# A change to a kernel

A Trainium2 kernel in raw Bass. Each change is traced through the code before it is run; then its result is given, and at the end why.

## The inputs

From the reference program:

~~~python
D_MODEL = 1024
BATCH = 1
SEQ = 256
DEPTH = 1
GDN_HEADS = 8
GDN_DK = 128
GDN_DV = 128
GDN_CONV = 4
GDN_CHUNK = 64
NSA_HEADS = 8
NSA_GROUPS = 2
NSA_DH = 128
CMP_BLOCK = 32
CMP_STRIDE = 16
CMP_HIDDEN = 256
SEL_BLOCK = 64
SEL_TOPN = 16
WINDOW = 512
NSA_Q_BLOCK = 32
FORCE_BONUS = 1000.0
REL_BUCKETS = 32
REL_MAX_DIST = 1024
FFN_HIDDEN = ((8 * D_MODEL + 3 * 256 - 1) // (3 * 256)) * 256
NORM_EPS = 1e-6
GDN_QK_W = GDN_HEADS * GDN_DK
GDN_V_W = GDN_HEADS * GDN_DV
NSA_W = NSA_HEADS * NSA_DH
NSA_KV_W = NSA_GROUPS * NSA_DH
IN_SPLITS = (GDN_QK_W, GDN_QK_W, GDN_V_W, GDN_V_W, GDN_HEADS, GDN_HEADS,
             NSA_W, 6 * NSA_KV_W, 3 * NSA_HEADS, 2 * D_MODEL)
IN_WIDTH = sum(IN_SPLITS)
kernel_name = "hybrid_gdn_nsa_gated_merge_swiglu"
_drawn_inputs = setup_inputs
def setup_inputs(seed: int = 0) -> dict:
    key = jax.random.key(seed)
    ks = jax.random.split(key, 21)
    L = DEPTH
    f32 = jnp.float32
    def nrm(k, shape, scale):
        return jax.random.normal(k, shape, f32) * scale
    dt = jnp.exp(jax.random.uniform(ks[5], (L, GDN_HEADS), f32, math.log(1e-3), math.log(1e-1)))
    return {
        "x": nrm(ks[0], (BATCH, SEQ, D_MODEL), 1.0),
        "norm1_w": 1.0 + nrm(ks[1], (L, D_MODEL), 0.02),
        "w_in": nrm(ks[2], (L, D_MODEL, IN_WIDTH), D_MODEL ** -0.5),
        "conv_w": nrm(ks[3], (L, GDN_CONV, 2 * GDN_QK_W + GDN_V_W), GDN_CONV ** -0.5),
        "a_log": jnp.log(jax.random.uniform(ks[4], (L, GDN_HEADS), f32, 1.0, 16.0)),
        "dt_bias": dt + jnp.log(-jnp.expm1(-dt)),
        "gdn_norm_w": 1.0 + nrm(ks[6], (L, GDN_DV), 0.02),
        "cmp_pe": nrm(ks[7], (L, 2, CMP_BLOCK, NSA_DH), 0.02),
        "cmp_w1": nrm(ks[8], (L, 2, CMP_BLOCK * NSA_DH, CMP_HIDDEN), (CMP_BLOCK * NSA_DH) ** -0.5),
        "cmp_w2": nrm(ks[9], (L, 2, CMP_HIDDEN, NSA_DH), CMP_HIDDEN ** -0.5),
        "q_norm_w": 1.0 + nrm(ks[10], (L, NSA_DH), 0.02),
        "k_norm_w": 1.0 + nrm(ks[11], (L, 3, NSA_DH), 0.02),
        "rel_bias": nrm(ks[12], (REL_BUCKETS, NSA_HEADS), 0.5),
        "w_proj_a": nrm(ks[13], (L, GDN_V_W, D_MODEL), GDN_V_W ** -0.5),
        "w_proj_b": nrm(ks[14], (L, NSA_W, D_MODEL), NSA_W ** -0.5),
        "w_out": nrm(ks[15], (L, D_MODEL, D_MODEL), D_MODEL ** -0.5),
        "norm2_w": 1.0 + nrm(ks[16], (L, D_MODEL), 0.02),
        "w_gate": nrm(ks[17], (L, D_MODEL, FFN_HIDDEN), D_MODEL ** -0.5),
        "w_up": nrm(ks[18], (L, D_MODEL, FFN_HIDDEN), D_MODEL ** -0.5),
        "w_down": nrm(ks[19], (L, FFN_HIDDEN, D_MODEL), FFN_HIDDEN ** -0.5),
    }
def setup_inputs(seed=0):
    import zlib
    import numpy as np
    out = dict(_drawn_inputs(seed))
    spreads = {}
    factors = {'norm1_w': 4.28,
     'gdn_norm_w': 8.0,
     'cmp_pe': 43.521,
     'q_norm_w': 8.0,
     'k_norm_w': 8.0,
     'norm2_w': 13.517,
     'rel_bias': 4.98}
    for name, (base, spread) in spreads.items():
        noise = np.random.default_rng([zlib.crc32(name.encode()), seed]).standard_normal(out[name].shape)
        drawn = base * np.exp(spread * noise) if base else spread * noise
        out[name] = jnp.asarray(drawn.astype(out[name].dtype))
    for name, factor in factors.items():
        out[name] = (out[name] * factor).astype(out[name].dtype)
    return out
~~~

## The kernel

This version passes the check below. Parts that the changes do not touch are left out, as marked.

~~~python
import math
from contextlib import ExitStack
import concourse.bass as bass
import numpy as np
from concourse import mybir
D_MODEL, SEQ = 1024, 256
HEADS, DH = 8, 128
GROUPS = 2
CMP_BLOCK, CMP_STRIDE, CMP_HIDDEN = 32, 16, 256
NCMP = SEQ // CMP_STRIDE - CMP_BLOCK // CMP_STRIDE + 1
CONV = 4
REL_BUCKETS, REL_MAX_DIST = 32, 1024
FFN = ((8 * D_MODEL + 3 * 256 - 1) // (3 * 256)) * 256
EPS = 1e-6
P = 128
TT = SEQ // P
KT = D_MODEL // P
CW = 256
LEVELS = int(math.log2(P))
NEG = -1e30
GQ, GK, GV, GZ = (i * D_MODEL for i in range(4))
GA = 4 * D_MODEL
NQ = GA + 2 * HEADS
NKV = NQ + D_MODEL
KV_W = GROUPS * DH
NGATE = NKV + 6 * KV_W
MGATE = NGATE + 3 * HEADS
NSMALL = 2 * HEADS + 3 * HEADS
# ... lines 29 to 45 left out
CHUNKS = weight_chunks()
AT = {k: n for n, k in enumerate(CHUNKS)}
# ... lines 48 to 84 left out
def hybrid_block(nc, x, norm1_w, w_in, conv_w, a_log, dt_bias, gdn_norm_w, cmp_pe, cmp_w1, cmp_w2,
# ... lines 86 to 90 left out
    with ctx:
        KB = 1024
# ... lines 93 to 100 left out
        def own(name, shape, dt=f32):
            n = int(np.prod(shape[1:])) * (1 if dt == u8 else 4)
            return at(name, take(n), shape, dt)
        NRAW, NSPL = 3, 2
        raw = [own(f"raw{i}", [P, KT, CW]) for i in range(NRAW)]
        w_hi = [own(f"w_hi{i}", [P, KT, CW], f32r) for i in range(NSPL)]
        w_lo = [own(f"w_lo{i}", [P, KT, CW], f32r) for i in range(NSPL)]
        h_hi, h_lo = own("h_hi", [P, KT, SEQ], f32r), own("h_lo", [P, KT, SEQ], f32r)
# ... lines 109 to 120 left out
        x_sb = ar(0, "x_sb", (P, TT, D_MODEL))
        xn_sb = ar(1, "xn_sb", (P, TT, D_MODEL))
# ... lines 123 to 132 left out
        gu = [ar(2, f"gu{i}", (P, SEQ), off=(2 + i) * KB) for i in range(2)]
# ... lines 134 to 158 left out
        wsm = at("wsm", sc_at + KB, [P, KT, NSMALL])
        wsm_hi = at("wsm_hi", pt_at, [P, KT, NSMALL], f32r)
        wsm_lo = at("wsm_lo", pt_at + 1280, [P, KT, NSMALL], f32r)
# ... lines 162 to 164 left out
        ident, upper, negmask = own("ident", [P, P]), own("upper", [P, P]), own("negmask", [P, P])
        vc = at("vc", cursor[0] - KB, [NCMP, GROUPS, DH])
        ones = own("ones", [P, 4])
        small_ch = ar(3, "small_ch", (NSMALL, SEQ))
# ... lines 169 to 174 left out
        bias_v = at("bias_v", pt_at + 2560, [HEADS, 384])
        cols_b = own("cols_b", [P, NROWS])
        small = own("small", [P, TT, NSMALL])
        rowvalid = own("rowvalid", [P, 1])
        par = own("par", [P, 2, HEADS])
        col = {n: own("c_" + n, [P, HEADS, TT]) for n in (
            "g", "gc", "gl", "eg", "beta", "hbeta", "nbeta", "kf", "rk", "rq", "rn", "ss", "of", "t0", "t1", "t2")}
        gates = own("gates", [P, TT, 3 * HEADS])
        ksum = own("ksum", [P, 8])
# ... lines 184 to 189 stand in the diff
        ps = [ctx.enter_context(nc.psum_tensor(f"ps{i}", [P, 512], f32)) for i in range(8)]
        stream_ps = ps[0:2]
        gdn_ps = ps[2:5]
        log_ps, pt_ps, pv_ps = ps[5], ps[6], ps[7]
        def sem(name):
# ... lines 195 to 200 stand in the diff
        bias_out, bias_in, bias_mm, bias_done = sem("bias_out"), sem("bias_in"), sem("bias_mm"), sem("bias_done")
        flip_ps = [ps[2], ps[3], ps[4], ps[6]]
        xres_in, out_done = sem("xres_in"), sem("out_done")
        ones_set, relb_set, d_init = sem("ones_set"), sem("relb_set"), sem("d_init")
        dve_step, act_step = sem("dve_step"), sem("act_step")
        pre_pe, pre_dve, pre_act = sem("pre_pe"), sem("pre_dve"), sem("pre_act")
        xss, xn_done = sem("xss"), sem("xn_done")
        tr_ready, h_hi_done, h_lo_done = sem("tr_ready"), sem("h_hi_done"), sem("h_lo_done")
        conv_acc, conv_th, conv_done, conv_sq, colsum = (sem(n) for n in (
            "conv_acc", "conv_th", "conv_done", "conv_sq", "colsum"))
        cols_ready, rk_ready, rq_ready, rn_ready = sem("cols_ready"), sem("rk_ready"), sem("rq_ready"), sem("rn_ready")
        g_mm = sem("g_mm")
        g_out = [sem(f"g_out{i}") for i in range(GRING)]
        et_ready, lvl0, kf_ready, ss_ready, on_ready = (sem(n) for n in (
            "et_ready", "lvl0", "kf_ready", "ss_ready", "on_ready"))
        small_raw, small_mm = sem("small_raw"), sem("small_mm")
        o_ready, of_ready, zt, zs_done = sem("o_ready"), sem("of_ready"), sem("zt"), sem("zs_done")
        nq_sq = sem("nq_sq")
        key_in, key_n = sem("key_in"), sem("key_n")
        flat_done = sem("flat_done")
        m_pe, m_out = sem("m_pe"), sem("m_out")
        hid_raw, hid_mm, hid_th, hid_done, pc_s, pc_e = (sem(n) for n in ("hid_raw", "hid_mm", "hid_th", "hid_done", "pc_s", "pc_e"))
        l_mm, s_done, e_done, p_done, t_mm, t_out, v_mm, v_out = (sem(n) for n in (
            "l_mm", "s_done", "e_done", "p_done", "t_mm", "t_out", "v_mm", "v_out"))
        ya_hi_done, ya_lo_done, yb_hi_done, yb_lo_done = (sem(n) for n in ("ya_hi_done", "ya_lo_done", "yb_hi_done", "yb_lo_done"))
        mg_done, pa_done, pb_read, mix_done, mix_hi_done, mix_lo_done = (sem(n) for n in (
            "mg_done", "pa_done", "pb_read", "mix_done", "mix_hi_done", "mix_lo_done"))
        x1_done, sg_done, gu_done, g_hi_done, g_lo_done, fin = (sem(n) for n in (
            "x1_done", "sg_done", "gu_done", "g_hi_done", "g_lo_done", "fin"))
        def wait_bank(eng, n):
            if n not in BANK_USE or BANK_USE[n] < 2:
                return
            m = BANK_USER[BANK_USE[n] - 2]
            kind, i = CHUNKS[m]
            if kind in COPIED:
                eng.wait_ge(copied, COPY_NO[m] + 1)
            elif kind in ("mga", "mgb"):
                eng.wait_ge(mg_done, i + 1 + (4 if kind == "mgb" else 0))
            else:
                eng.wait_ge({"gz": zs_done, "pa": pa_done, "pb": pb_read, "wo": x1_done, "gu": gu_done}[kind], i + 1)
# ... lines 241 to 261 left out
        def wait_use(eng, name, b):
            u = stage_use(name, b)
            eng.wait_ge(g_out[u % GRING], u // GRING + 1)
# ... lines 265 to 271 left out
            return pcol(name, b).unsqueeze(2).to_broadcast([P, 4, P])
        block = ctx.enter_context(nc.Block())
        @block.sync
        def _(sp):
# ... lines 276 to 281 stand in the diff
                for where, src in chunk_source(n):
                    r = raw[n % NRAW]
                    dst = r[:, :, where] if where is not None else r[:].rearrange("p k c -> p (k c)").rearrange("p (k c) -> p k c", k=2)
# ... lines 285 to 291 stand in the diff
                t, c = i // 2, i % 2
                sp.dma_start(out[0].rearrange("(t p) d -> p t d", p=P)[:, t, c * 512:(c + 1) * 512],
                             out_sb[:, t, c * 512:(c + 1) * 512]).then_inc(out_done, 16)
            sp.wait_ge(out_done, 64)
        @block.gpsimd
        def _(pool):
            nc.gpsimd.memset(ones[:], 1.0).then_inc(ones_set, 1)
            nc.gpsimd.memset(ones_sq[:], 1.0).then_inc(ones_set, 1)
            nc.gpsimd.memset(relb[:], 1.0).then_inc(relb_set, 1)
            pool.wait_ge(relb_set, 1)
            pool.dma_start(relb[0:REL_BUCKETS, :], rel_bias).then_inc(misc_in, 16)
            pool.dma_start(onehot[:], c_onehot).then_inc(misc_in, 16)
            pool.dma_start(cmp2[:], cmp_w2[0].rearrange("c (k p) d -> p c k d", p=P)).then_inc(misc_in, 16)
            pool.dma_start(rowvalid[:], c_rowvalid).then_inc(misc_in, 16)
# ... lines 306 to 312 stand in the diff
            pool.dma_start(levels[:], c_levels).then_inc(levels_in, 16)
            pool.wait_ge(conv_done, 12)
            pool.wait_ge(colsum, 8)
# ... lines 316 to 325 left out
        def _(act):
            count = [0]
            def link(ins):
                count[0] += 1
                ins.then_inc(act_step, 1)
                act.wait_ge(act_step, count[0])
            act.dma_start(rows_a[:], conv_w[0].rearrange("j (c p) -> (j c) p", p=P)).then_inc(vec_in, 16)
            act.dma_start(rows_b[ROW_N1:ROW_N1 + KT, :], norm1_w[0].rearrange("(k p) -> k p", p=P)).then_inc(vec_in, 16)
            act.dma_start(rows_b[ROW_N2:ROW_N2 + KT, :], norm2_w[0].rearrange("(k p) -> k p", p=P)).then_inc(vec_in, 16)
            act.dma_start(rows_b[ROW_GDN:ROW_GDN + 1, :], gdn_norm_w).then_inc(vec_in, 16)
# ... lines 336 to 365 stand in the diff
                link(nc.scalar.activation(col["t0"][:], col["t0"][:], ACT.Ln, bias=ones[:, 0:1]))
                act.wait_ge(misc_in, 96)
                nc.scalar.activation(par[:, 0, :], par[:, 0, :], ACT.Exp)
                nc.scalar.activation(col["beta"][:], small[:, :, HEADS:2 * HEADS].rearrange("p t h -> p h t"), ACT.Tanh, scale=0.5)
                nc.scalar.activation(gates[:], small[:, :, 2 * HEADS:], ACT.Tanh, scale=0.5).then_inc(pre_act, 1)
            def decay_factors():
                act.wait_ge(cols_ready, 2)
                nc.scalar.activation(col["eg"][:], col["gc"][:], ACT.Exp)
                nc.scalar.activation(col["kf"][:], col["gl"][:], ACT.Exp).then_inc(pre_act, 1)
            def evacuate(n):
# ... lines 376 to 381 left out
                if kind in ("gk", "gq", "gv"):
# ... lines 383 to 385 left out
                    else:
                        act.wait_ge(pre_dve, 1)
# ... lines 388 to 391 left out
                elif kind == "gz":
# ... lines 393 to 396 left out
                    nc.scalar.activation(gate_t[:], bank, ACT.Tanh, scale=0.5).then_inc(zt, 1)
                elif kind == "nq":
                    nc.scalar.activation(nqT[:, 2 * i:2 * i + 2, :], bank, ACT.Copy).then_inc(copied, 1)
# ... lines 400 to 402 left out
                    nc.scalar.activation(nsq[:], nqT[:, 2 * i:2 * i + 2, :], ACT.Square).then_inc(nq_sq, 1)
                elif kind in ("ks", "kw"):
                    j = 0 if kind == "ks" else 1
                    nc.scalar.activation(key_tok[:, j, :, :].rearrange("p a d -> p (a d)"), stream_ps[u % 2][:], ACT.Copy).then_inc(copied, 1)
                    act.wait_ge(copied, COPY_NO[n] + 1)
                    for q in range(4):
                        nc.scalar.activation(sc[j][:].rearrange("p a c -> p (a c)")[:, q * DH:(q + 1) * DH], key_tok[:, j, q, :], ACT.Square,
                                             accum_out=ksum[:, 4 * j + q:4 * j + q + 1]).then_inc(key_in, 1)
                elif kind in ("vs", "vw"):
                    dst = vs if kind == "vs" else vw
                    nc.scalar.activation(dst[:].rearrange("p t g d -> p (t g d)"), stream_ps[u % 2][:], ACT.Copy).then_inc(copied, 1)
                elif kind in ("kc", "vc"):
                    j = 0 if kind == "kc" else 1
                    nc.scalar.activation(cmp_raw[:, j, :, :], bank, ACT.Copy).then_inc(copied, 1)
# ... lines 417 to 452 left out
            def gdn(name):
                for b in range(NB):
# ... lines 455 to 471 left out
                    elif name == "v1":
                        act.wait_ge(g_mm, u + 1)
                        link(nc.scalar.activation(problems(AXb, b)[:, 1:4:2, :], b4[:, 0:2, :], ACT.Copy))
                        for hh in range(2):
                            h = 2 * b + hh
                            ins = nc.scalar.activation(problems(Db, b)[:, 2 * hh + 1, :], b4[:, 2 + hh, :], ACT.Copy,
                                                       scale=col["eg"][:, h, 1:2])
# ... lines 479 to 482 left out
                    elif name == "o1":
                        act.wait_ge(o_ready, b + 1)
                        for q in range(4):
                            ins = nc.scalar.activation(problems(kn, b)[:, q, :], problems(kT, b)[:, q, :], ACT.Square,
                                                       accum_out=pcol("ss", b)[:, q:q + 1]).then_inc(ss_ready, 1)
            def misc(m):
                if m in (TURN_KS, TURN_KW):
# ... lines 490 to 492 left out
                    nc.scalar.activation(dst, log_ps[:].rearrange("p (t g c) -> p t g c", t=TT, g=GROUPS), ACT.Copy,
                                         scale=wk[:, 1 + j:2 + j]).then_inc(m_out, 1)
                elif m == TURN_KC:
                    act.wait_ge(m_pe, m + 1)
                    nc.scalar.activation(kcT[:, :, 0:NCMP], log_ps[:, 0:32].rearrange("p (g c) -> p g c", g=GROUPS)[:, :, 0:NCMP],
                                         ACT.Copy, scale=wk[:, 0:1]).then_inc(m_out, 1)
                elif m == W2_V:
                    act.wait_ge(m_pe, m + 1)
                    nc.scalar.activation(vc[:].rearrange("p g d -> p (g d)"), log_ps[0:NCMP, 0:GROUPS * DH], ACT.Copy).then_inc(m_out, 1)
                elif m == LOGITS_C:
                    act.wait_ge(pc_s, 1)
                    nc.scalar.activation(pc[:], pc[:], ACT.Exp).then_inc(pc_e, 1)
                elif m >= TURN_PC:
                    act.wait_ge(m_pe, m + 1)
                    q = 4 * (m - TURN_PC)
                    nc.scalar.activation(pcT[:, q:q + 4, :], log_ps[0:NCMP, :].rearrange("p (a c) -> p a c", a=4), ACT.Copy).then_inc(m_out, 1)
            def hidden(c):
                act.wait_ge(hid_mm, c + 1)
                nc.scalar.activation(hid[:, c, :, :].rearrange("p a m -> p (a m)"), ps[7][:, 0:64], ACT.Tanh, scale=0.5).then_inc(hid_th, 1)
            def unit(i):
                if i < len(UNITS):
# ... lines 514 to 516 left out
                    for a in range(2):
                        nc.scalar.activation(sc[i % 3][:, a, 0:w], sc[i % 3][:, a, 0:w], ACT.Exp,
                                             bias=scol["nm"][:, 2 * (i % 3) + a:2 * (i % 3) + a + 1],
                                             accum_out=scol["se"][:, 2 * (i % 3) + a:2 * (i % 3) + a + 1]).then_inc(e_done, 1)
                if 2 <= i < len(UNITS) + 2:
# ... lines 522 to 527 left out
                    nc.scalar.activation(pt[j % 2][:, 0:nb, :], pt_ps[:].rearrange("p (a c) -> p a c", a=4)[:, 0:nb, :], ACT.Copy).then_inc(t_out, 1)
                if i >= 3:
# ... lines 530 to 532 left out
                    nc.scalar.activation(nqT[:, h, t * P:(t + 1) * P], pv_ps[:, 0:P], ACT.Copy).then_inc(v_out, 1)
            def second_norm():
                for k in range(KT):
                    act.wait_ge(tr_ready, 4 + k // 2 + 1)
                    nc.scalar.activation(h_hi[:, k, :], ps[2 + k // 2][:, (k % 2) * SEQ:(k % 2 + 1) * SEQ], ACT.Copy,
                                         scale=cols_b[:, ROW_N2 + k:ROW_N2 + k + 1]).then_inc(h_hi_done, 1)
            for n in range(len(CHUNKS) + 1):
# ... lines 540 to 546 stand in the diff
                        evacuate(n - 1)
                    if CHUNKS[n - 1] in LAST_OF_KIND:
                        evacuate_late(n - 1)
                    if n == AT["gu", 0]:
                        second_norm()
                    if n + 1 < len(CHUNKS):
                        split_hi(n + 1)
                    if conv_phase:
# ... lines 555 to 565 stand in the diff
                        nc.scalar.activation(ya_hi[:, 2 * b:2 * b + 2, :], zsT[:, 2 * b:2 * b + 2, :], ACT.Copy).then_inc(ya_hi_done, 1)
                for half in range(2):
                    for name in slot_stages(n, half):
                        gdn(name)
                    if n - 1 in (AT["cmpk", 3], AT["cmpv", 3]):
                        c = 0 if n - 1 == AT["cmpk", 3] else 1
                        if half == 0:
                            act.wait_ge(half_done, 2 * n)
                            nc.scalar.activation(hid_tok[:], ps[6][0:32, 0:CW], ACT.Copy).then_inc(hid_raw, 1)
# ... lines 575 to 583 left out
                if n == AT["mgb", 0]:
                    act.wait_ge(v_out, len(UNITS))
                    for b in range(NB):
                        nc.scalar.activation(yb_hi[:, 2 * b:2 * b + 2, :], nqT[:, 2 * b:2 * b + 2, :], ACT.Copy).then_inc(yb_hi_done, 1)
        @block.vector
        def _(dve):
            count = [0]
            def link(ins):
                count[0] += 1
                ins.then_inc(dve_step, 1)
                dve.wait_ge(dve_step, count[0])
            def split_lo(n):
                dve.wait_ge(raw_in[n % NRAW], 16 * loads_before(n))
                dve.wait_ge(hi_done, n + 1)
                nc.vector.tensor_tensor(w_lo[n % NSPL][:], raw[n % NRAW][:], w_hi[n % NSPL][:].bitcast(f32),
                                        ALU.subtract).then_inc(lo_done, 1)
            def rsqrt(y, xx, u, done=None):
                link(nc.vector.tensor_scalar(u.bitcast(i32), xx.bitcast(i32), 1, None, ALU.logical_shift_right))
                link(nc.vector.tensor_scalar(y.bitcast(i32), u.bitcast(i32), -1, 0x5F3759DF, ALU.mult, ALU.add))
                for k in range(3):
                    link(nc.vector.tensor_tensor(u, y, y, ALU.mult))
                    link(nc.vector.scalar_tensor_tensor(u, u, -0.5, xx, ALU.mult, ALU.mult))
                    last = nc.vector.scalar_tensor_tensor(y, u, 1.5, y, ALU.add, ALU.mult)
                    if done is None or k < 2:
                        link(last)
                    else:
                        last.then_inc(done, 1)
            def normalise(src, dst, norms_before):
                dve.wait_ge(xss, norms_before + TT)
                link(nc.vector.tensor_scalar(scol["x"][:, 2:4], scol["x"][:, 0:2], 1.0 / D_MODEL, EPS, ALU.mult, ALU.add))
                rsqrt(scol["x"][:, 4:6], scol["x"][:, 2:4], scol["x"][:, 6:8])
                for t in range(TT):
                    nc.vector.tensor_scalar(dst[:, t, :], src[:, t, :], scol["x"][:, 4 + t:5 + t], None, ALU.mult).then_inc(xn_done, 1)
            def h_low(before, row):
                for k in range(KT):
                    dve.wait_ge(h_hi_done, before + 2 * (k // 2) + 2)
                    nc.vector.scalar_tensor_tensor(h_lo[:, k, :], ps[2 + k // 2][:, (k % 2) * SEQ:(k % 2 + 1) * SEQ],
                                                   cols_b[:, row + k:row + k + 1], h_hi[:, k, :].bitcast(f32),
# ... lines 622 to 640 stand in the diff
                dve.wait_ge(misc_in, 96)
                a = small[:, :, 0:HEADS].rearrange("p t h -> p h t")
                link(nc.vector.tensor_tensor(col["t1"][:], a, par[:, 1, :].unsqueeze(2).to_broadcast([P, HEADS, TT]), ALU.add))
                link(nc.vector.tensor_scalar(col["t2"][:], col["t1"][:], -1.0, None, ALU.mult))
                nc.vector.tensor_tensor(col["t0"][:], col["t1"][:], col["t2"][:], ALU.min).then_inc(cols_ready, 1)
                link(nc.vector.tensor_scalar(col["t1"][:], col["t1"][:], 0.0, None, ALU.max))
                dve.wait_ge(pre_act, 2)
                link(nc.vector.tensor_tensor(col["t1"][:], col["t1"][:], col["t0"][:], ALU.add))
                link(nc.vector.scalar_tensor_tensor(col["g"][:], col["t1"][:], -1.0, par[:, 0, :].unsqueeze(2).to_broadcast([P, HEADS, TT]), ALU.mult, ALU.mult))
                link(nc.vector.tensor_scalar(col["beta"][:], col["beta"][:], 0.5, 0.5, ALU.mult, ALU.add))
                nc.vector.tensor_scalar(col["hbeta"][:], col["beta"][:], 0.5, None, ALU.mult)
                nc.vector.tensor_scalar(col["nbeta"][:], col["beta"][:], -1.0, None, ALU.mult)
                nc.vector.tensor_scalar(gates[:], gates[:], 0.5, 0.5, ALU.mult, ALU.add).then_inc(pre_dve, 1)
            def decay_factors():
                dve.wait_ge(pre_pe, 5)
                link(nc.vector.tensor_copy(col["gc"][:].rearrange("p h t -> p (h t)"), ps[7][:, 384:400]))
                nc.vector.tensor_tensor(col["gl"][:].rearrange("p h t -> p (h t)"), ps[7][:, 400:416],
                                        col["gc"][:].rearrange("p h t -> p (h t)"), ALU.subtract).then_inc(cols_ready, 1)
                dve.wait_ge(pre_act, 3)
                link(nc.vector.tensor_tensor(col["kf"][:, :, 1], col["beta"][:, :, 1], col["eg"][:, :, 1], ALU.mult))
# ... lines 661 to 675 left out
            def conv_finish(k):
# ... lines 677 to 679 left out
                nc.vector.scalar_tensor_tensor(dst, v(cth[k % 2]), 1.0, v(cacc[k % 2]), ALU.add, ALU.mult).then_inc(conv_done, 1)
# ... lines 681 to 770 left out
            def misc(m):
                if m == W2_K:
                    dve.wait_ge(m_pe, m + 1)
                    link(nc.vector.tensor_copy(kc[:].rearrange("p g d -> p (g d)"), log_ps[0:NCMP, 0:GROUPS * DH]))
                    for g in range(GROUPS):
                        link(nc.vector.tensor_tensor_reduce(sc[0][0:NCMP, 0, 0:DH], kc[:, g, :], kc[:, g, :], 1.0, 0.0, ALU.mult, ALU.add,
                                                            accum_out=scol["d"][0:NCMP, g:g + 1]))
# ... lines 778 to 801 left out
            def unit(i):
                if i < len(UNITS):
# ... lines 804 to 812 left out
                    nc.vector.tensor_reduce(scol["nm"][:, 2 * (i % 3):2 * (i % 3) + 2], s, AX.X, ALU.max, negate=True).then_inc(s_done, 1)
# ... lines 814 to 824 left out
            def evacuate(n):
# ... lines 826 to 830 left out
                if kind == "gz":
                    dve.wait_ge(zt, i + 1)
                    nc.vector.scalar_tensor_tensor(zsT[:, 2 * i:2 * i + 2, :], gate_t[:], 1.0, bank, ALU.add, ALU.mult).then_inc(zs_done, 1)
                elif kind == "pa":
                    dve.wait_ge(mg_done, i + 1)
                    dve.wait_ge(half_done, 2 * n + 2)
                    nc.vector.scalar_tensor_tensor(mix[:, 2 * i:2 * i + 2, :], gates_t[i % 2][:], 1.0, bank, ALU.add, ALU.mult).then_inc(pa_done, 1)
                elif kind == "pb":
                    dve.wait_ge(mg_done, 4 + i + 1)
                    dve.wait_ge(half_done, 2 * n + 2)
                    nc.vector.scalar_tensor_tensor(pmix[:], gates_t[i % 2][:], 1.0, bank, ALU.add, ALU.mult).then_inc(pb_read, 1)
                elif kind == "wo":
                    dve.wait_ge(half_done, 2 * n + 2)
                    dve.wait_ge(xres_in, 16)
                    nc.vector.tensor_tensor(x1[:, :, i * CW:(i + 1) * CW], x1[:, :, i * CW:(i + 1) * CW], bank, ALU.add).then_inc(x1_done, 1)
                elif kind == "gu":
# ... lines 847 to 849 left out
                    nc.vector.tensor_tensor(gu[i % 2][:], sg[i % 2][:], bank[:, 1, :], ALU.mult).then_inc(gu_done, 1)
            def evacuate_late(n):
                kind, i = CHUNKS[n]
                if kind == "pb":
                    dve.wait_ge(pb_read, i + 1)
                    nc.vector.tensor_tensor(mix[:, 2 * i:2 * i + 2, :], mix[:, 2 * i:2 * i + 2, :], pmix[:], ALU.add).then_inc(mix_done, 1)
                    dve.wait_ge(mix_hi_done, i + 1)
                    nc.vector.scalar_tensor_tensor(mix_lo[:, 2 * i:2 * i + 2, :], mix[:, 2 * i:2 * i + 2, :], 0.5,
                                                   mix_hi[:, 2 * i:2 * i + 2, :].bitcast(f32), ALU.mult, ALU.subtract).then_inc(mix_lo_done, 1)
                elif kind == "gu":
                    dve.wait_ge(g_hi_done, i + 1)
                    nc.vector.tensor_tensor(g_lo[i % 4][:], gu[i % 2][:], g_hi[i % 4][:].bitcast(f32), ALU.subtract).then_inc(g_lo_done, 1)
            for n in range(len(CHUNKS) + 1):
# ... lines 863 to 869 stand in the diff
                    if CHUNKS[n - 1] in LAST_OF_KIND:
                        evacuate_late(n - 1)
                    if n == AT["gu", 0]:
                        dve.wait_ge(xss, TT + 4 * TT)
                        link(nc.vector.tensor_reduce(scol["x"][:, 0:2], xs[:], AX.X, ALU.add))
                        normalise(x1, x1n, 4 * TT)
                        h_low(KT, ROW_N2)
                    if n + 1 < len(CHUNKS):
                        split_lo(n + 1)
                    if CHUNKS[n - 1] not in LAST_OF_KIND:
                        evacuate_late(n - 1)
                if 2 <= n <= FIRST_STAGE_SLOT:
# ... lines 882 to 894 stand in the diff
                if n == 7:
                    dve.wait_ge(colsum, 4)
                    inverse_norm("rk", ps[5], 0.25, EPS, 0.5).then_inc(rk_ready, 1)
                    dve.wait_ge(rk_ready, 1)
                if n == 11:
                    dve.wait_ge(colsum, 8)
                    inverse_norm("rq", ps[6], 0.25, EPS, 0.5 * DH ** -0.5).then_inc(rq_ready, 1)
                    dve.wait_ge(rq_ready, 1)
                for half in range(2):
# ... lines 904 to 910 left out
                    if half == 0:
                        if n == AT["cmpv", 0]:
                            dve.wait_ge(colsum, 12)
                            inverse_norm("rn", ps[7], 1.0 / DH, EPS, 1.0).then_inc(rn_ready, 1)
# ... lines 915 to 927 left out
                if n == AT["mgb", 0]:
                    for b in range(NB):
                        dve.wait_ge(yb_hi_done, b + 1)
                        nc.vector.tensor_tensor(yb_lo[:, 2 * b:2 * b + 2, :], nqT[:, 2 * b:2 * b + 2, :], yb_hi[:, 2 * b:2 * b + 2, :].bitcast(f32), ALU.subtract).then_inc(yb_lo_done, 1)
            for i in range(4):
                dve.wait_ge(half_done, 2 * len(CHUNKS))
                t, c = i // 2, i % 2
                nc.vector.tensor_tensor(out_sb[:, t, c * 512:(c + 1) * 512], x1[:, t, c * 512:(c + 1) * 512], ps[4 + i][:], ALU.add).then_inc(fin, 1)
        @block.tensor
        def _(pe):
            def three(pairs, bank, lhs, rhs, start, stop):
                (lh, ll), (rh, rl) = pairs
                pe.matmul(bank, lhs(lh), rhs(rh), start=start, stop=False)
                pe.matmul(bank, lhs(lh), rhs(rl), start=False, stop=False)
                return pe.matmul(bank, lhs(ll), rhs(rh), start=False, stop=stop)
            def transpose(o, i, n=P):
                return pe.transpose(o, i, ident[0:n, 0:n])
            def to_channels(src, before):
                pe.wait_ge(xn_done, before)
                for k in range(KT):
                    for t in range(TT):
                        o = (k % 2) * SEQ + t * P
                        last = transpose(ps[2 + k // 2][:, o:o + P], src[:, t, k * P:(k + 1) * P])
# ... lines 951 to 953 left out
            pe.wait_ge(vec_in, 112)
            transpose(ps[7][:, 0:CONV * 24], rows_a[:], CONV * 24).then_inc(pre_pe, 1)
            transpose(ps[7][:, P:P + NROWS], rows_b[:], NROWS).then_inc(pre_pe, 1)
# ... lines 957 to 970 stand in the diff
                pe.wait_ge(ones_set, 2)
                for t in range(TT):
                    pe.matmul(ps[7][:, 384 + t:400:2], upper[:], col["g"][:, :, t], start=True, stop=True)
                    last = pe.matmul(ps[7][:, 400 + t:416:2], ones_sq[:], col["g"][:, :, t], start=True, stop=True)
                last.then_inc(pre_pe, 1)
            def half_chunk(n, half):
                kind, i = CHUNKS[n]
                hi, lo = w_hi[n % NSPL], w_lo[n % NSPL]
# ... lines 979 to 984 stand in the diff
                    acts, split = (ya_hi, ya_lo), (ya_hi_done, ya_lo_done)
                if kind == "pb":
                    acts, split = (yb_hi, yb_lo), (yb_hi_done, yb_lo_done)
                if kind == "wo":
                    acts, split = (mix_hi, mix_lo), (mix_hi_done, mix_lo_done)
                if n == AT["gu", 0] and half == 0:
                    to_channels(x1n, 2 * TT)
# ... lines 992 to 1002 left out
                elif kind == "dn":
# ... lines 1004 to 1008 left out
                    for t in range(TT):
                        for c in range(2):
                            last = three(((gh, gl), (h2, l2)), ps[4 + 2 * t + c][:],
                                         lambda a: a[:, t * P:(t + 1) * P], lambda a: a[:, half, c * 512:(c + 1) * 512],
                                         tile_no == 0, tile_no == FFN // P - 1)
# ... lines 1014 to 1022 stand in the diff
                        if kind in TOKEN_MAJOR:
                            last = three((acts, (hi, lo)), bank, lambda a: a[:, k, half * P:(half + 1) * P], lambda a: a[:, k, :],
                                         k == 0, k == KT - 1)
                        else:
                            last = three(((hi, lo), acts), bank, lambda a: a[:, k, half * P:(half + 1) * P], lambda a: a[:, k, :],
                                         k == 0, k == KT - 1)
# ... lines 1029 to 1036 left out
            def gdn(name):
                for b in range(NB):
# ... lines 1039 to 1046 left out
                    if name == "row":
                        pe.wait_ge(pre_dve, 5)
# ... lines 1049 to 1115 left out
            def misc(m):
# ... lines 1117 to 1135 left out
                elif m == LOGITS_C:
                    pe.wait_ge(copied, COPY_NO[AT["nq", 3]] + 1)
# ... lines 1138 to 1180 left out
                            last = pe.matmul(o, values[:, k, g, :], pt[j % 2][:, a * (t + 1) + k, :], start=False, stop=(a == 1 and k == t))
                    last.then_inc(v_mm, 1)
            for n in range(len(CHUNKS)):
                kind, _ = CHUNKS[n]
# ... lines 1185 to 1197 stand in the diff
                                      start=True, stop=True).then_inc(bias_mm, 1)
                    if 3 <= n <= 10 and half == 0:
                        k = n - 3
                        if k == 4:
                            pe.wait_ge(bias_done, 4)
                        column_sums(csq[k % 2], ps[5] if k < 4 else ps[6], 4 * (k % 4), conv_sq, k + 1)
                    if AT["nq", 0] + 1 <= n <= AT["nq", 3] + 1 and half == 1:
                        k = n - AT["nq", 0] - 1
# ... lines 1206 to 1222 left out
def shape_constants():
    i = np.arange(P)
    ident = np.eye(P, dtype=np.float32)
    upper = (i[:, None] <= i[None, :]).astype(np.float32)
    negmask = np.where(i[:, None] <= i[None, :], 0.0, NEG).astype(np.float32)
# ... lines 1228 to 1259 left out
~~~

## The check

Each version is built for the chip and then run in the instruction-level simulator with its race detector on. The run must end, and the outputs must be finite and agree with the reference within bounds. A version can fail by a data race, a semaphore race, a deadlock, NaN or inf, wrong values, a read of memory that it has not written, or a refusal by the build. The simulator fills memory that was never written with NaN and refuses most reads of bytes that still belong to an earlier tile. The race detector takes semaphore waits and drains, with what follows from them, as order. Queue order serves between TensorE's matmuls and transposes, except in the row-tile case below; on another engine it does not order a compute instruction's write after an earlier compute instruction's read, whatever the distance. It also counts as data races, when nothing orders them, two engines on one PSUM bank and 32-partition quadrant, reads included; two matmuls from different row tiles of one tiling mode into one bank and quadrant; and two Pool instructions in which different Q7 cores both read or both write the same 16 partitions, the cores being counted from each operand's start partition. A wait on an engine's compute instruction covers its earlier compute instructions. Most reads of SBUF or PSUM bytes last written under another tensor's name are refused, padding included.

## Change 1, to the kernel above

~~~diff
--- before.py
+++ after.py
@@ -184,6 +184,7 @@
         kr = own("kr", [P, 8])
         wk = own("wk", [P, 3])
         zw = own("zw", [P, 1])
+        warm = own("warm", [P, 1])
         scol = {n: own("s_" + n, [P, 8]) for n in ("c", "d", "x", "nm", "se", "fac")}
         xs = own("xs", [P, TT, 4])
         kcT = own("kcT", [P, GROUPS, 16])
@@ -195,6 +196,8 @@
             return ctx.enter_context(nc.semaphore(name))
         raw_in = [sem(f"raw_in{i}") for i in range(NRAW)]
         hi_done, lo_done = sem("hi_done"), sem("lo_done")
+        first_hi, first_lo = sem("first_hi"), sem("first_lo")
+        rstd_ready = sem("rstd_ready")
         half_done = sem("half_done")
         copied = sem("copied")
         x_in, vec_in, ident_in, const_in, levels_in, small_in, misc_in = sem("x_in"), sem("vec_in"), sem("ident_in"), sem("const_in"), sem("levels_in"), sem("small_in"), sem("misc_in")
@@ -276,6 +279,8 @@
             sp.dma_start(x_sb[:], x[0].rearrange("(t p) d -> p t d", p=P)).then_inc(x_in, 16)
             sp.dma_start(ident[:], c_ident).then_inc(ident_in, 16)
             def load_chunk(n):
+                if n == NRAW:
+                    sp.wait_ge(first_lo, 1)
                 if n >= NRAW:
                     sp.wait_ge(hi_done, n - NRAW + 1)
                     sp.wait_ge(lo_done, n - NRAW + 1)
@@ -285,7 +290,14 @@
                     sp.dma_start(dst, src).then_inc(raw_in[n % NRAW], 16)
             load_chunk(0)
             sp.wait_ge(vec_in, 112)
-            for n in range(1, len(CHUNKS)):
+            load_chunk(1)
+            sp.dma_start(upper[:], c_upper).then_inc(const_in, 16)
+            sp.dma_start(negmask[:], c_negmask).then_inc(const_in, 16)
+            load_chunk(2)
+            wi = w_in[0].rearrange("(k p) n -> p k n", p=P)
+            sp.dma_start(wsm[:, :, 0:2 * HEADS], wi[:, :, GA:GA + 2 * HEADS]).then_inc(small_in, 16)
+            sp.dma_start(wsm[:, :, 2 * HEADS:], wi[:, :, NGATE:NGATE + 3 * HEADS]).then_inc(small_in, 16)
+            for n in range(3, len(CHUNKS)):
                 load_chunk(n)
             for i in range(4):
                 sp.wait_ge(fin, i + 1)
@@ -306,7 +318,10 @@
             pool.dma_start(par[:, 0, :], a_log[0:1, :].to_broadcast([P, HEADS])).then_inc(misc_in, 16)
             pool.dma_start(par[:, 1, :], dt_bias[0:1, :].to_broadcast([P, HEADS])).then_inc(misc_in, 16)
             pool.dma_start(flip[:], c_flip).then_inc(bias_in, 16)
-            pool.wait_ge(pre_dve, 4)
+            pool.wait_ge(hi_done, 1)
+            nc.gpsimd.tensor_tensor(w_lo[0][:, KT // 2:, :], raw[0][:, KT // 2:, :], w_hi[0][:, KT // 2:, :].bitcast(f32),
+                                    ALU.subtract).then_inc(lo_done, 1)
+            pool.wait_ge(pre_dve, 3)
             pool.dma_start(bias_rows, bias_v[:]).then_inc(bias_out, 16)
             pool.wait_ge(bias_out, 16)
             pool.dma_start(bias_up[:], bass.AP(bias_rows.tensor, 0, [[1, P], [384, HEADS], [1, SEQ]])).then_inc(bias_in, 16)
@@ -336,30 +351,32 @@
             act.dma_start(rows_b[ROW_QN:ROW_QN + 1, :], q_norm_w).then_inc(vec_in, 16)
             act.dma_start(rows_b[ROW_KN:ROW_KN + 3, :], k_norm_w[0]).then_inc(vec_in, 16)
             act.dma_start(rows_b[ROW_PE:NROWS, :], cmp_pe[0].rearrange("c j d -> (c j) d")).then_inc(vec_in, 16)
-            wi = w_in[0].rearrange("(k p) n -> p k n", p=P)
-            act.dma_start(wsm[:, :, 0:2 * HEADS], wi[:, :, GA:GA + 2 * HEADS]).then_inc(small_in, 16)
-            act.dma_start(wsm[:, :, 2 * HEADS:], wi[:, :, NGATE:NGATE + 3 * HEADS]).then_inc(small_in, 16)
-            act.dma_start(upper[:], c_upper).then_inc(const_in, 16)
-            act.dma_start(negmask[:], c_negmask).then_inc(const_in, 16)
             def split_hi(n):
                 act.wait_ge(raw_in[n % NRAW], 16 * loads_before(n))
                 if n >= NSPL:
                     act.wait_ge(half_done, 2 * (n - NSPL) + 2)
                 nc.scalar.activation(w_hi[n % NSPL][:], raw[n % NRAW][:], ACT.Copy).then_inc(hi_done, 1)
+            act.wait_ge(ones_set, 1)
+            nc.scalar.activation(warm[:], ones[:, 0:1], ACT.Exp)
             act.wait_ge(x_in, 16)
-            for t in range(TT):
-                nc.scalar.activation(xn_sb[:, t, :], x_sb[:, t, :], ACT.Square, accum_out=scol["x"][:, t:t + 1]).then_inc(xss, 1)
-            split_hi(0)
-            act.wait_ge(small_in, 32)
-            nc.scalar.activation(wsm_hi[:], wsm[:], ACT.Copy).then_inc(pre_act, 1)
+            nc.scalar.activation(xn_sb[:, 0, :], x_sb[:, 0, :], ACT.Square, accum_out=scol["x"][:, 0:1]).then_inc(xss, 1)
+            act.wait_ge(rstd_ready, 1)
+            nc.scalar.activation(xn_sb[:, 1, :], x_sb[:, 1, :], ACT.Copy, scale=scol["x"][:, 5:6]).then_inc(xn_done, 1)
+            act.wait_ge(raw_in[0], 16)
+            nc.scalar.activation(w_hi[0][:, 0:KT // 2, :], raw[0][:, 0:KT // 2, :], ACT.Copy).then_inc(first_hi, 1)
+            nc.scalar.activation(w_hi[0][:, KT // 2:, :], raw[0][:, KT // 2:, :], ACT.Copy).then_inc(hi_done, 1)
             for k in range(KT):
                 act.wait_ge(tr_ready, k // 2 + 1)
                 if k == 0:
                     act.wait_ge(pre_dve, 2)
                 nc.scalar.activation(h_hi[:, k, :], ps[2 + k // 2][:, (k % 2) * SEQ:(k % 2 + 1) * SEQ], ACT.Copy,
                                      scale=cols_b[:, ROW_N1 + k:ROW_N1 + k + 1]).then_inc(h_hi_done, 1)
-            act.wait_ge(pre_pe, 4)
-            nc.scalar.activation(small_ch[:], ps[1][0:NSMALL, 0:SEQ], ACT.Copy).then_inc(small_raw, 1)
+            def small_split():
+                act.wait_ge(small_in, 32)
+                nc.scalar.activation(wsm_hi[:], wsm[:], ACT.Copy).then_inc(pre_act, 1)
+            def small_out():
+                act.wait_ge(pre_pe, 4)
+                nc.scalar.activation(small_ch[:], ps[7][0:NSMALL, 0:SEQ], ACT.Copy).then_inc(small_raw, 1)
             def small_gates():
                 act.wait_ge(cols_ready, 1)
                 link(nc.scalar.activation(col["t0"][:], col["t0"][:], ACT.Exp))
@@ -540,7 +557,6 @@
                 kind, i = CHUNKS[n] if n < len(CHUNKS) else (None, 0)
                 if n == 0:
                     split_hi(1)
-                    small_gates()
                 else:
                     conv_phase = n <= FIRST_STAGE_SLOT
                     if not conv_phase:
@@ -555,11 +571,17 @@
                         evacuate(n - 1)
                     if CHUNKS[n - 1] not in LAST_OF_KIND:
                         evacuate_late(n - 1)
-                if n == 1:
-                    decay_factors()
                 for k in {FIRST_STAGE_SLOT: [n - 2, n - 1]}.get(n, [n - 2] if 2 <= n < FIRST_STAGE_SLOT else []):
                     conv_step(k, 0)
                     conv_step(k, 1)
+                if n == 2:
+                    small_split()
+                if n == 3:
+                    small_out()
+                if n == 4:
+                    small_gates()
+                if n == 5:
+                    decay_factors()
                 if n == AT["mga", 1]:
                     act.wait_ge(zs_done, 4 + NB)
                     for b in range(NB):
@@ -622,19 +644,30 @@
                                                    ALU.mult, ALU.subtract).then_inc(h_lo_done, 1)
             nc.vector.memset(cin[0][:, :, 0:3], 0.0)
             nc.vector.memset(cin[1][:, :, 0:3], 0.0).then_inc(pre_dve, 1)
-            normalise(x_sb, xn_sb, 0)
+            dve.wait_ge(x_in, 16)
+            nc.vector.tensor_tensor_reduce(xn_sb[:, 1, :], x_sb[:, 1, :], x_sb[:, 1, :], 1.0, 0.0, ALU.mult, ALU.add,
+                                           accum_out=scol["x"][:, 1:2]).then_inc(xss, 1)
+            dve.wait_ge(xss, TT)
+            link(nc.vector.tensor_scalar(scol["x"][:, 2:4], scol["x"][:, 0:2], 1.0 / D_MODEL, EPS, ALU.mult, ALU.add))
+            rsqrt(scol["x"][:, 4:6], scol["x"][:, 2:4], scol["x"][:, 6:8], rstd_ready)
+            dve.wait_ge(rstd_ready, 1)
+            nc.vector.tensor_scalar(xn_sb[:, 0, :], x_sb[:, 0, :], scol["x"][:, 4:5], None, ALU.mult).then_inc(xn_done, 1)
             dve.wait_ge(pre_pe, 2)
             link(nc.vector.tensor_copy(cols_a[:], ps[7][:, 0:CONV * 24]))
             nc.vector.tensor_copy(cols_b[:], ps[7][:, P:P + NROWS]).then_inc(pre_dve, 1)
             dve.wait_ge(pre_dve, 2)
             link(nc.vector.tensor_scalar(wk[:], cols_b[:, ROW_KN:ROW_KN + 3], cols_b[:, ROW_QN:ROW_QN + 1], DH ** -0.5, ALU.mult, ALU.mult))
             link(nc.vector.tensor_scalar(zw[:], cols_b[:, ROW_GDN:ROW_GDN + 1], 0.5, None, ALU.mult))
-            split_lo(0)
-            dve.wait_ge(pre_act, 1)
-            nc.vector.tensor_tensor(wsm_lo[:], wsm[:], wsm_hi[:].bitcast(f32), ALU.subtract).then_inc(pre_dve, 1)
+            dve.wait_ge(raw_in[0], 16)
+            dve.wait_ge(first_hi, 1)
+            nc.vector.tensor_tensor(w_lo[0][:, 0:KT // 2, :], raw[0][:, 0:KT // 2, :], w_hi[0][:, 0:KT // 2, :].bitcast(f32),
+                                    ALU.subtract).then_inc(first_lo, 1)
             h_low(0, ROW_N1)
             dve.wait_ge(pre_pe, 3)
             nc.vector.tensor_copy(bias_v[:], ps[6][0:HEADS, 0:384]).then_inc(pre_dve, 1)
+            def small_split():
+                dve.wait_ge(pre_act, 1)
+                nc.vector.tensor_tensor(wsm_lo[:], wsm[:], wsm_hi[:].bitcast(f32), ALU.subtract).then_inc(pre_dve, 1)
             def small_gates():
                 dve.wait_ge(small_mm, 1)
                 link(nc.vector.tensor_copy(small[:].rearrange("p t c -> p (t c)"), ps[7][:, 256:256 + TT * NSMALL]))
@@ -863,7 +896,6 @@
                 kind, _ = CHUNKS[n] if n < len(CHUNKS) else (None, 0)
                 if n == 0:
                     split_lo(1)
-                    small_gates()
                 else:
                     if n > FIRST_STAGE_SLOT:
                         evacuate(n - 1)
@@ -882,13 +914,17 @@
                     conv_finish(n - 2)
                 if 1 <= n < FIRST_STAGE_SLOT:
                     conv(n - 1)
-                if n == 1:
+                if n == 2:
+                    small_split()
+                if n == 4:
+                    small_gates()
+                if n == 5:
                     decay_factors()
                 if n == AT["mga", 1]:
                     for b in range(NB):
                         dve.wait_ge(ya_hi_done, b + 1)
                         nc.vector.tensor_tensor(ya_lo[:, 2 * b:2 * b + 2, :], zsT[:, 2 * b:2 * b + 2, :], ya_hi[:, 2 * b:2 * b + 2, :].bitcast(f32), ALU.subtract).then_inc(ya_lo_done, 1)
-                if n == 2:
+                if n == 3:
                     for i in range(4):
                         dve.wait_ge(bias_mm, i + 1)
                         nc.vector.tensor_copy(bias_g[:, 2 * i:2 * i + 2, :].rearrange("p h c -> p (h c)"), flip_ps[i][:]).then_inc(bias_done, 1)
@@ -957,14 +993,13 @@
             to_channels(xn_sb, TT)
             pe.wait_ge(misc_in, 96)
             pe.matmul(ps[6][0:HEADS, 0:384], relb[:], onehot[:], start=True, stop=True).then_inc(pre_pe, 1)
-            pe.wait_ge(pre_act, 1)
-            pe.wait_ge(pre_dve, 3)
-            for k in range(KT):
-                pe.wait_ge(h_hi_done, k + 1)
-                pe.wait_ge(h_lo_done, k + 1)
-                last = three(((wsm_hi, wsm_lo), (h_hi, h_lo)), ps[1][0:NSMALL, 0:SEQ],
-                             lambda a: a[:, k, :], lambda a: a[:, k, :], k == 0, k == KT - 1)
-            last.then_inc(pre_pe, 1)
+            def small_columns():
+                pe.wait_ge(pre_act, 1)
+                pe.wait_ge(pre_dve, 4)
+                for k in range(KT):
+                    last = three(((wsm_hi, wsm_lo), (h_hi, h_lo)), ps[7][0:NSMALL, 0:SEQ],
+                                 lambda a: a[:, k, :], lambda a: a[:, k, :], k == 0, k == KT - 1)
+                last.then_inc(pre_pe, 1)
             def decay_columns():
                 pe.wait_ge(const_in, 32)
                 pe.wait_ge(pre_dve, 5)
@@ -979,6 +1014,8 @@
                 if half == 0:
                     pe.wait_ge(hi_done, n + 1)
                     pe.wait_ge(lo_done, n + 1)
+                    if n == 0:
+                        pe.wait_ge(first_lo, 1)
                     wait_bank(pe, n)
                 acts, split = (h_hi, h_lo), None
                 if kind == "pa":
@@ -1014,9 +1051,9 @@
                 else:
                     bank = stream_ps[BANK_USE[n] % 2][:, half * SEQ:(half + 1) * SEQ]
                     for k in range(KT):
-                        if n == AT["gu", 0] and half == 0:
-                            pe.wait_ge(h_hi_done, KT + k + 1)
-                            pe.wait_ge(h_lo_done, KT + k + 1)
+                        if n in (0, AT["gu", 0]) and half == 0:
+                            pe.wait_ge(h_hi_done, (KT if n else 0) + k + 1)
+                            pe.wait_ge(h_lo_done, (KT if n else 0) + k + 1)
                         if split and i == 0 and half == 0 and k % 2 == 0:
                             for parts in split:
                                 pe.wait_ge(parts, k // 2 + 1)
@@ -1185,13 +1222,16 @@
                 for half in range(2):
                     last = half_chunk(n, half)
                     last.then_inc(half_done, 1)
-                    if n == 0 and half == 0:
+                    if n == 3 and half == 0:
+                        small_columns()
+                    if n == 3 and half == 1:
                         pe.wait_ge(small_raw, 1)
                         for t in range(TT):
                             last = transpose(ps[7][:, 256 + t * NSMALL:256 + (t + 1) * NSMALL], small_ch[:, t * P:(t + 1) * P], NSMALL)
                         last.then_inc(small_mm, 1)
-                    if n == 1 and half == 1:
+                    if n == 4 and half == 1:
                         decay_columns()
+                    if n == 2 and half == 1:
                         pe.wait_ge(bias_in, 32)
                         for i in range(4):
                             pe.matmul(flip_ps[i][:], flip[:], bias_up[:, 2 * i:2 * i + 2, :].rearrange("p h c -> p (h c)"),
~~~

### Trace

1. The hunks, in order.
- A `warm` [P,1] buffer is added.
- Semaphores `first_hi`, `first_lo` and `rstd_ready` are added.
- `load_chunk(3)` also waits for `first_lo`.
- SP takes over the `upper`, `negmask` and `wsm` loads.
- Pool gains a subtract into `w_lo[0][:, 4:8, :]` that increments `lo_done`; its later `pre_dve` wait goes from 4 to 3.
- ACT gets a warm Exp, squares only row block 0, scales block 1, and splits chunk 0 in two parts. `small_split`, `small_out`, `small_gates` and `decay_factors` move to slots 2, 3, 4 and 5.
- DVE squares block 1, normalises block 0, and subtracts only k 0..3 of chunk 0 (`first_lo`). Its small work moves to slots 2, 4 and 5, and its bias copies to slot 3.
- PE moves the small matmuls from `ps[1]` to `ps[7]` at slot 3. Small transposes go after chunk 3, decay columns after chunk 4, flip matmuls after chunk 2. Chunk 0 gains `first_lo`, `h_hi_done` and `h_lo_done` waits.

2. First norm. ACT writes `scol["x"][:, 0:1]` and DVE writes `scol["x"][:, 1:2]`; each adds 1 to `xss`. DVE waits for `xss` 2, the sum of both, so either arrival order is harmless. `rstd_ready` is incremented once, on the last `rsqrt` step (k = 2). ACT waits for it before it overwrites `xn_sb[:, 1, :]`, which also orders that write after DVE's reduce output. DVE overwrites `xn_sb[:, 0, :]` after `xss` 2, which covers ACT's square. PE waits for `xn_done` 2, again the total. This part closes.

3. `warm` reads `ones[:, 0:1]`. ACT waits for `ones_set` 1, and the two Pool memsets can raise that count. Could the second memset meet the wait before the first? A wait on an engine's compute instruction covers its earlier compute instructions under the check, and both increments come from the Pool queue in order, so the first memset is covered.

4. `pre_dve` recount: memset 1, `cols_b` 2, `bias_v` 3, `wsm_lo` 4, gates 5. Pool's wait for 3 covers `bias_v`, `small_columns` waits for 4, and `decay_columns` waits for 5. `pre_act` stays 1 (`wsm_hi`), 2 (gates), 3 (decay). `pre_pe` stays 1, 2, 3 (bias), 4 (small), 5 (decay). All of these come from a single engine each.

5. Bank 7. `small_columns` writes `ps[7][0:40, 0:256]` after `pre_dve` 4, past DVE's reads of the same bank. ACT reads it after `pre_pe` 4. PE returns to the bank after `small_raw` 1, writing columns 256..335. DVE reads those after `small_mm`, and decay columns 384..415 follow `pre_dve` 5. In between, PE uses streaming banks 0/1 and bank 5. Each hand-over of bank 7 has a wait.

6. Flip banks 2, 3, 4 and 6 at slot 2: chunk 0 has waited for `h_hi_done` 8 and `h_lo_done` 8, closing 2..4. Bank 6 was read into `bias_v`; `bias_in` 32 needs `bias_up`, issued after Pool's wait for `pre_dve` 3. That closes bank 6. Bank 6's column sums at slot 7 wait for `bias_done` 4.

7. Deadlock around slots 2 to 5. `small_out` on ACT at slot 3 needs PE through chunk 3 half 0 and `small_columns`. Chunk 3 needs `hi_done` 4 and `lo_done` 4, made in slot 2, and `wsm_hi`/`wsm_lo`, also slot 2. PE then waits for `small_raw` after half 1. ACT's `split_hi(4)` needs `half_done` 6, already reached at the end of chunk 2. At slot 4, `split_hi(5)` needs `half_done` 8, raised before the small transposes. Slot 5's decay needs `pre_pe` 5 after chunk 4. No cycle appears.

8. Chunk 0's low part. The writers are:
`nc.gpsimd.tensor_tensor(w_lo[0][:, KT // 2:, :], ...).then_inc(lo_done, 1)` on Pool, and DVE's k 0..3 part on `first_lo`. The halves are disjoint and the Pool operands are SBUF, which it may access. Pool's `hi_done` 1 covers both ACT halves.
The next increment of `lo_done` is DVE's `split_lo(1)`. Previously both chunk 0 and chunk 1 increments came from DVE in order; now they come from two engines. Does anything order `split_lo(1)` after Pool's subtract?

9. `split_lo(1)` waits for `raw_in[1]` and `hi_done` 2. `hi_done` 2 is ACT's `split_hi(1)`, which follows ACT's `h_hi` loop. That loop waits for `tr_ready` and `pre_dve` 2, reached through PE's `to_channels` and DVE. Earlier on DVE, `h_low` waits for `h_hi_done`, and the `bias_v` copy waits for `pre_pe` 3. PE reaches `pre_pe` 3 after `misc_in` 96, raised by Pool DMAs queued before the subtract. None of these needs Pool's subtract to have run. Pool's later increments, `bias_out` and `bias_in`, are first needed at PE slot 2.

10. The waits affected: PE at chunk 0 has `pe.wait_ge(lo_done, 1)` and `pe.wait_ge(first_lo, 1)`. With Pool late, DVE's chunk 1 increment lifts `lo_done` from 0 to 1. PE then passes and reads `w_lo[0][:, 4:8, :]` unwritten. `first_lo` covers only DVE's k 0..3, and the new `h_lo_done` waits cover only DVE work. SP's `sp.wait_ge(lo_done, 1)` in `load_chunk(3)` has the same ambiguity over `raw[0]`, which Pool reads; `first_lo` again says nothing of Pool. From `lo_done` 2 on, both increments are needed, because `split_lo(2)` needs `hi_done` 3, hence `half_done` 2, hence PE past chunk 0.

11. On expected timing Pool would usually finish first, since `hi_done` 1 precedes the `h_hi` work; values may then be right. The Trainium skill states that engines run independently and order only through semaphores, so this timing is no order.

12. Left-out lines hold the arena and the offsets of the buffers near `wsm`, `pt_at` and `small_ch`, so their longer lives cannot be settled from the printed lines.

13. Forecast: the fault met first is the `lo_done` wait for 1, which increments from two unordered engines, Pool's chunk 0 and DVE's chunk 1, can each satisfy. The detector should report that as a semaphore race; the data race on `w_lo[0]` is its consequence. The banks, counters and norm split are expected to hold.

Verdict before the run: it fails with a semaphore race (chance of passing: 7 in 100).

### Result

The version failed with a semaphore race.

~~~text
SemaphoreRace: DVE (I-1546) increments semaphore 104:lo_done from 1 to 2 and is not ordered after SP (I-196)'s wait for it >= 1, which can be met by Pool (I-491) (incremented it to 1) and also by this update: on hardware the wait may pass after either.
~~~

## Trying a fix

Step 10 already found this: SP (I-196)'s `lo_done` wait for 1 in `load_chunk(3)` can pass on Pool (I-491)'s increment or on DVE (I-1546)'s chunk 1 increment. Swapping the two chunk 0 targets leaves `lo_done` to DVE alone and `first_lo` to Pool alone, which mends PE's wait too.

~~~diff
--- before.py
+++ after.py
@@ -321,5 +321,5 @@
             pool.wait_ge(hi_done, 1)
             nc.gpsimd.tensor_tensor(w_lo[0][:, KT // 2:, :], raw[0][:, KT // 2:, :], w_hi[0][:, KT // 2:, :].bitcast(f32),
-                                    ALU.subtract).then_inc(lo_done, 1)
+                                    ALU.subtract).then_inc(first_lo, 1)
             pool.wait_ge(pre_dve, 3)
             pool.dma_start(bias_rows, bias_v[:]).then_inc(bias_out, 16)
@@ -662,5 +662,5 @@
             dve.wait_ge(first_hi, 1)
             nc.vector.tensor_tensor(w_lo[0][:, 0:KT // 2, :], raw[0][:, 0:KT // 2, :], w_hi[0][:, 0:KT // 2, :].bitcast(f32),
-                                    ALU.subtract).then_inc(first_lo, 1)
+                                    ALU.subtract).then_inc(lo_done, 1)
             h_low(0, ROW_N1)
             dve.wait_ge(pre_pe, 3)
~~~

All `lo_done` increments now come from DVE in chunk order, and `first_lo` has one increment, Pool's. SP before reloading `raw[0]` and PE before chunk 0 wait for both, so both halves are covered. Totals and space stay as they were. The remaining risk is a second fault in the moved small work, whose buffers overlap arenas in left-out lines and now live through slots 2 to 5. That risk is moderate. Chance of passing: 79 in 100.

The patched version passed the check.

The run confirms the cause and the swap of targets under the check; the patched version was not run on a chip. The patch cures the fault: SP and PE now wait for both halves of chunk 0, with no more waits than before. It gives up nothing, since Pool still subtracts its half beside DVE. The feared second fault in the moved small work did not show.

## Why change 1 failed

An increment that a wait did not count is safe if it is ordered after that wait, or after the increments counted; DVE's was ordered after neither. Before the change DVE made every `lo_done` increment, in order.

A chip could be harmed: the Trainium skill says engines run in parallel and synchronise only through semaphores. With Pool late, SP could reload `raw[0]` while Pool reads it, and PE could read `w_lo[0][:, KT // 2:, :]` before it is written (not run).

The trace in hindsight. The forecast before the first run was right. Steps 8 to 10 decided it: two engines on `lo_done` and nothing ordering them.

Step 10 is false in "From `lo_done` 2 on, both increments are needed". Its reason is circular: PE can pass chunk 0 on DVE's increment. Without Pool, `split_lo(1)`, `split_lo(2)` and `split_lo(3)` give 1, 2, 3, so waits for 2 and 3 can pass too. The first wait that needs Pool to be past its subtract is at the flip matmuls, through `bias_in` 32.

The data races that step 10 adds are not in the message; the patched version orders those accesses. Step 12 rested on left-out lines; the patched version keeps those placements and passed, which settles that doubt for this check only.

To carry over. When part of an engine's work moves to another engine that increments the same semaphore, test each wait on it against every set of increments that can reach its value. Do not count a wait that is itself ambiguous as proof that the other engine has finished.
